# A change to a kernel

A Trainium2 kernel in Tile. Each change is traced through the code before it is run; then its result is given, and at the end why.

## The inputs

From the reference program:

~~~python
D_MODEL = 1024
BATCH = 1
SEQ = 256
DEPTH = 1
HEAD_DIM = 64
MIX_WIDTH = D_MODEL
WIDTH_A = MIX_WIDTH // 2
WIDTH_B = MIX_WIDTH - WIDTH_A
N_HEADS_A = WIDTH_A // HEAD_DIM
DIFF_V_DIM = 2 * HEAD_DIM
N_HEADS_B = WIDTH_B // DIFF_V_DIM
DILATED_PATTERNS = ((128, 1), (512, 4), (2048, 16))
D_FF = 2816
CONV_WIDTH = 3
NUM_BUCKETS = 32
MAX_DISTANCE = 2048
N_BIAS_HEADS = N_HEADS_A + N_HEADS_B
Q_BLOCK = 128
EPS = 1e-6
NEG = -1e30
PROJ_WIDTH = 3 * WIDTH_A + 2 * N_HEADS_B * 2 * HEAD_DIM + WIDTH_B
CTX_LEN = 256
GRID_W = 64
MIX_WIDTH_2 = D_MODEL
HY_WIDTH = MIX_WIDTH_2 // 2
HG_WIDTH = MIX_WIDTH_2 - HY_WIDTH
HG_HEADS = 4
HG_HEAD_DIM = HG_WIDTH // HG_HEADS
HY_ORDER = 2
HY_SHORT = 3
HY_BANDS = 16
HY_POS_DIM = 2 * HY_BANDS + 1
HY_FILTER_HIDDEN = 64
HY_DECAY_TARGET = 1e-2
HY_FAST_DECAY = 0.3
HY_SLOW_DECAY = 1.5
HY_WINDOW_SHIFT = 0.05
CHUNK = 64
N_EXPERTS = 16
CAPACITY_FACTOR = 2
EXPERT_FF = 2 * D_MODEL
IN_COLS = 3 * HY_WIDTH + 5 * HG_WIDTH
def setup_inputs(seed=0):
    out = dict(first_inputs(seed))
    for name, value in second_inputs(seed + 1).items():
        if name != "x":
            out[name + "_2"] = value
    return out
def setup_inputs(seed=0):
    import zlib
    import numpy as np
    out = dict(_drawn_inputs(seed))
    spreads = {}
    factors = {'norm1_g': 3.06,
     'q_norm_a': 7.298,
     'k_norm_a': 8.0,
     'q_norm_b': 6.647,
     'k_norm_b': 6.339,
     'lambda_k1': 7.873,
     'lambda_q2': 8.0,
     'lambda_k2': 8.0,
     'conv_b': 4.768,
     'ctx_2': 8.0,
     'c_ctx_2': 8.0,
     'ada_b_2': 3.243,
     'norm1_g_2': 3.586,
     'hy_conv_b_2': 8.0,
     'hy_freq1_2': 8.0,
     'hy_freq2_2': 8.0,
     'hy_norm_g_2': 6.25,
     'hg_lb_2': 8.0,
     'hg_norm_g_2': 8.0,
     'norm2_g_2': 6.467}
    for name, (base, spread) in spreads.items():
        noise = np.random.default_rng([zlib.crc32(name.encode()), seed]).standard_normal(out[name].shape)
        drawn = base * np.exp(spread * noise) if base else spread * noise
        out[name] = __import__('jax').numpy.asarray(drawn.astype(out[name].dtype))
    for name, factor in factors.items():
        out[name] = (out[name] * factor).astype(out[name].dtype)
    return out
~~~

## The kernel

This version passes the check below. Parts that the changes do not touch are left out, as marked.

~~~python
import math
from contextlib import ExitStack
import numpy as np
import concourse.bass as bass
import concourse.tile as tile
from concourse import mybir
F32 = mybir.dt.float32
F32R = mybir.dt.float32r
U8 = mybir.dt.uint8
I32 = mybir.dt.int32
AF = mybir.ActivationFunctionType
OP = mybir.AluOpType
PSUM = bass.MemoryType.PSUM
DRAM = bass.MemoryType.DRAM
D = 1024
S = 256
KT = D // 128
F1 = 2816
NE = 16
CAP = 32
FE = 2048
EPS = 1e-6
# ... lines 23 to 51 left out
def _constants():
    f32 = np.float32
    p = np.arange(128)
    ident = np.eye(128, dtype=f32)
# ... lines 56 to 83 left out
    win = (np.exp(-t * deltas[None, :]) + f32(0.05)).astype(f32)
    tt = np.arange(L)
    th = 2 * np.pi * ((np.outer(tt, tt)) % 512) / 512
    fc = np.cos(th)
# ... lines 88 to 91 left out
    ic = fc.T * wt
    is_ = fs.T * wt
    lay = lambda a: a.reshape(2, 128, -1).transpose(1, 0, 2).reshape(128, -1).astype(f32)
    c2 = [zT, lay(win), lay(fc), lay(fs)]
# ... lines 96 to 113 left out
def drive(main, *sides):
    done = [0] * len(sides)
    for i, f in enumerate(main):
        f()
        for j, (g, m) in enumerate(sides):
            while done[j] * len(main) < m * (i + 1):
# ... lines 120 to 126 stand in the diff
        self.keep = es.enter_context(tc.tile_pool(name="keep", bufs=1))
        self.ring = es.enter_context(tc.tile_pool(name="ring", bufs=1))
        self.ps = es.enter_context(tc.tile_pool(name="ps", bufs=1, space=PSUM))
        self.dr = es.enter_context(tc.tile_pool(name="dr", bufs=1, space=DRAM))
        self.nl = 0
        self.sin = None
        self.pool_share = 3
    def raw(self, name="raw"):
        return self.ring.tile([128, 1024], F32, name=name, tag="raw", bufs=self.NRAW)
    def w(self, name):
        return self.cross.tile([128, 512], F32R, name=name, tag="w", bufs=self.NW)
    def hx(self, name, dt=F32):
        return self.cross.tile([128, 1024], dt, name=name, tag="hx", bufs=8)
    def cx(self, name, dt=F32):
        return self.cross.tile([128, 1024], dt, name=name, tag="cx", bufs=3)
    def s4(self, name, dt=F32):
        return self.sb.tile([128, 1024], dt, name=name, tag="s4", bufs=self.NS4)
    def s2(self, name, dt=F32, tag="s2"):
        return self.sb.tile([128, 512], dt, name=name, tag=tag, bufs=self.NS2[tag])
    def n2(self, name, dt=F32):
        return self.nb.tile([128, 512], dt, name=name, tag="n2", bufs=self.NN2)
    def s1(self, name, tag="s1"):
        return self.sb.tile([128, 256], F32, name=name, tag=tag, bufs=self.NS1[tag])
    def tiny(self, name, n):
        return self.nb.tile([128, n], F32, name=name, tag=name, bufs=2)
    def yx(self, name, dt=F32):
        return self.keep.tile([128, 1024], dt, name=name, tag="yx", bufs=4)
    def bank(self, tag, name, bufs=1):
        return self.ps.tile([128, 512], F32, name=name, tag=tag, bufs=bufs)
    def mm(self, name="mm"):
        return self.bank("mm", name, 2)
    def pj(self, name="pj"):
        return self.bank("pj", name, 2)
    def acc(self, name):
        return [self.bank(f"b{i}", name) for i in range(4)]
# ... lines 162 to 181 left out
    def proj_T(self, w, c0, hn, ps):
        mm = self.nc.tensor.matmul
# ... lines 184 to 193 left out
    def proj_R(self, w, c0, hn, ps):
        mm = self.nc.tensor.matmul
# ... lines 196 to 205 left out
    def down(self, w, k0, xs, acc, first, last):
        nc = self.nc
        ws = []
        for kk in range(2):
            raw = self.raw()
# ... lines 211 to 232 left out
    def rsqrt_cols(self, x):
        v = self.nc.vector
        n = x.shape[1]
        y, a = self.tiny("ry", n), self.tiny("ra", n)
        v.tensor_scalar(y.bitcast(I32), x.bitcast(I32), 1, None, op0=OP.arith_shift_right)
        v.tensor_scalar(y.bitcast(I32), y.bitcast(I32), -1.0, float(0x5F3759DF), op0=OP.mult, op1=OP.add)
        for _ in range(3):
            v.scalar_tensor_tensor(a, y, -0.5, x, op0=OP.mult, op1=OP.mult)
            v.tensor_mul(a, a, y)
            v.scalar_tensor_tensor(y, a, 1.5, y, op0=OP.add, op1=OP.mult)
        return y
    def rsqrt(self, ms, y, a):
        nc = self.nc
        if self.sin is not None:
            with self.tc.issue_after(self.sin.ins):
                nc.scalar.preload_act_table_set("natural_log_exp_and_others")
                nc.scalar.activation(y, ms, AF.Ln, bias=self.eps)
            self.sin = None
        else:
            nc.scalar.activation(y, ms, AF.Ln, bias=self.eps)
        nc.scalar.activation(y, y, AF.Exp, scale=-0.5)
        nc.vector.scalar_tensor_tensor(a, ms, EPS, y, op0=OP.add, op1=OP.mult)
        nc.vector.scalar_tensor_tensor(a, a, -0.5, y, op0=OP.mult, op1=OP.mult)
        nc.vector.scalar_tensor_tensor(y, a, 1.5, y, op0=OP.add, op1=OP.mult)
        return y
# ... lines 258 to 265 left out
    def residual(self, acc, gate, logits=None):
# ... lines 267 to 269 left out
        else:
            ms = self.mm("ms")
# ... lines 272 to 295 left out
    def normed(self, ms):
        rs = self.n2("rs")
        self.rsqrt(ms[:, :256], rs[:, :256], rs[:, 256:])
        for b in range(4):
            x = self.n2("xs").rearrange("p (a b) -> p a b", a=2)
            self.nc.vector.tensor_tensor(out=x, in0=self.h[:, 2 * b:2 * b + 2, :],
                                         in1=rs[:, None, :256].to_broadcast([128, 2, 256]), op=OP.mult)
            yield x
# ... lines 304 to 319 left out
    def norm_part(self, of, gain, dst, i, extra=None, ps=None):
# ... lines 321 to 323 left out
        ms = ps or self.bank("b2", "nms")
        nc.tensor.matmul(ms, self.o128, o, start=True, stop=True)
        y = self.rsqrt(ms, y, a)
        nc.vector.scalar_tensor_tensor(o, of, gain, y, op0=OP.mult, op1=OP.mult)
        if extra is not None:
            nc.vector.tensor_tensor(out=o, in0=o, in1=extra, op=OP.mult)
        r, l = (x[:, 512 * i:512 * i + 512] for x in dst)
        self.split(o, r, l, nc.vector)
        return [(r[:, j * 256:j * 256 + 256], l[:, j * 256:j * 256 + 256]) for j in range(2)]
    def ada(self, w, stat, bias, c0, n, cols):
        nc = self.nc
        ps = self.bank("b1", "ada")
        for k in range(KT):
            for i in range(n // 2):
                raw = self.raw()
                nc.sync.dma_start(out=raw, in_=w[k * 128:k * 128 + 128, c0 + i * 1024:c0 + i * 1024 + 1024])
                for g in range(2):
                    q = 32 * (2 * i + g)
                    nc.tensor.matmul(ps[q:q + 32, :], stat[:, k, :], raw[:, g * 512:g * 512 + 512],
                                     start=k == 0, stop=k == KT - 1)
            if k < KT - 1:
                yield
        self.ada_cols(self.ada_rows(ps, n), "b1", bias, c0, n, cols)
        yield
    def ada_rows(self, ps, n):
        rows = self.n2("arow")[:32 * n]
        self.nc.scalar.activation(rows, ps[:32 * n], AF.Copy)
        return rows
    def ada_cols(self, rows, tag, bias, c0, n, cols):
        nc = self.nc
        tp = self.bank(tag, "adat", 2 if tag == "mm" else 1).rearrange("p (j r) -> p j r", j=4)
        for j in range(4):
            nc.tensor.transpose(tp[:, j, :32 * n], rows[:, j * 128:j * 128 + 128], self.ident[:32 * n, :32 * n])
        o = c0 // 128
        v4 = lambda x: x.rearrange("p (g j) -> p g j", g=n)
        for i, c in enumerate(cols):
            src = tp[:, :, :32 * n].rearrange("p j (g r) -> p g j r", g=n)[:, :, :, 16 * i]
            nc.vector.tensor_tensor(out=v4(c[:, o:o + 4 * n]), in0=src, in1=v4(self.v(bias, o, 4 * n)), op=OP.add)
    def ada_v(self, w, act, bias, c0, cols):
# ... lines 363 to 369 stand in the diff
            else:
                nc.vector.tensor_scalar(a, raw, act[:, 0:1], None, op0=OP.mult)
            if k < KT - 1:
                yield
        ps = self.mm("ada")
        for g in range(2):
# ... lines 376 to 380 left out
        self.ada_cols(rows, "mm", bias, c0, 2, [cols])
    def silu_rep(self, cols, name):
        nc = self.nc
        n = len(cols)
        st = self.mid.tile([128, KT, 32], F32, name=name)
        acts = []
        for i, c in enumerate(cols):
            a = self.mid.tile([128, KT], F32, name=f"{name}c{i}")
            acts.append(a)
            nc.scalar.activation(a, c, AF.Silu)
            w = 32 // n
            nc.vector.tensor_copy(st[:, :, i * w:(i + 1) * w], a[:, :, None].to_broadcast([128, KT, w]))
        return st, acts[0]
    def scale_cols(self, g, sc, name):
        o = self.keep.tile([128, 8], F32, name=name)
        self.nc.vector.scalar_tensor_tensor(o, sc, 1.0, g, op0=OP.add, op1=OP.mult)
        return o
    def adas(self):
        A = self.A
        w1, w2 = A["in_w_ada"][0], A["in_ada_w_2"][0]
        yield from self.ada(w2, self.st2, "ada_b_2", 0, 4, [self.mod2, self.mod2c])
# ... lines 402 to 409 left out
    def consts(self):
        nc, A, keep, cross = self.nc, self.A, self.keep, self.cross
# ... lines 412 to 414 left out
        self.ident = keep.tile([128, 128], F32, name="ident")
# ... lines 416 to 426 left out
        self.mod2 = keep.tile([128, 48], F32, name="mod2")
# ... lines 428 to 443 left out
        self.win = self.s4("win")
        nc.sync.dma_start(out=self.win, in_=A["in_k_c2"][:, 256:1280])
    def consts_2(self):
        nc, A = self.nc, self.A
# ... lines 448 to 451 left out
    def dft(self):
        c2 = self.s4("c2")
        self.nc.sync.dma_start(out=c2, in_=self.A["in_k_c2"][:, 1280:])
        self.fc = c2[:, :512].rearrange("p (t c) -> p t c", t=2)
        self.fs = c2[:, 512:].rearrange("p (t c) -> p t c", t=2)
    def late_consts(self):
        nc, A, cross = self.nc, self.A, self.cross
# ... lines 459 to 462 left out
        self.zero = self.mid.tile([128, 256], F32, name="zero")
        nc.vector.memset(self.zero, 0.0)
        a0, a1 = self.v("hg_lb_2", 0, 8), self.v("hg_lb_2", 8, 8)
        mx = self.tiny("mx", 8)
        nc.vector.tensor_max(mx, a0, a1)
        e0, e1 = self.tiny("e0", 8), self.tiny("e1", 8)
        nc.vector.tensor_sub(e0, a0, mx)
        nc.vector.tensor_sub(e1, a1, mx)
        with self.tc.issue_after(self.late.ins):
# ... lines 472 to 478 left out
        nc.vector.tensor_scalar(self.olb, self.lb, -1.0, 1.0, op0=OP.mult, op1=OP.add)
    def rel_bias_rows(self):
        nc, A = self.nc, self.A
# ... lines 482 to 485 left out
        ps = self.mm("rbps")
        nc.tensor.matmul(ps[:12, :], rb, oh, start=True, stop=True)
        sbt = self.s2("rbs", tag="bias")
        nc.vector.tensor_copy(sbt[:12], ps[:12])
        self.bias_d = self.dr.tile([12, 512], F32, name="bias_d")
# ... lines 491 to 497 stand in the diff
                k = 2 * b + j
                for t in range(2):
                    nc.tensor.transpose(ps[:, j, t * 128:t * 128 + 128], self.xrow[t][:, k * 128:k * 128 + 128], self.ident)
            nc.scalar.activation(self.h[:, 2 * b:2 * b + 2, :], ps, AF.Copy)
            self.squares(b, ms)
        return ms
    def sin_layer(self, ps, b, fr, out):
        nc = self.nc
        a, k = self.s1("sa"), self.s1("sk")
        nc.vector.tensor_scalar(a, ps, b, fr, op0=OP.add, op1=OP.mult)
        magic = 12582912.0
        nc.vector.tensor_scalar(k, a, 1.0 / (2 * math.pi), magic, op0=OP.mult, op1=OP.add)
        nc.vector.tensor_scalar(k, k, magic, None, op0=OP.subtract)
        c1 = 6.28125
        c2 = np.float32(2 * math.pi - c1)
        c2 = float((c2.view(np.uint32) & np.uint32(0xFFFFF000)).view(np.float32))
        c3 = 2 * math.pi - c1 - c2
        for cc in (c1, c2, c3):
            nc.vector.scalar_tensor_tensor(a, k, -cc, a, op0=OP.mult, op1=OP.add)
# ... lines 517 to 519 left out
    def filters(self):
        nc, A = self.nc, self.A
        hs = self.zT
        for i in range(2):
            ps = self.bank("b2", "fps")
            nc.tensor.matmul(ps[:, :256], self.w12[:, i * 128:i * 128 + 128], hs, start=True, stop=True)
            o = self.s1("fh")
            sin = self.sin_layer(ps[:, :256], self.v(f"hy_pos_b{i + 1}_2"), self.v(f"hy_freq{i + 1}_2"), o)
            hs = o
# ... lines 529 to 531 left out
        win = self.win.rearrange("p (t c) -> p t c", t=2)
        hw = []
        l1 = self.bank("b2", "l1")
        for t in range(2):
            x = [self.s4("hw").rearrange("p (d c) -> p d c", d=2) for _ in range(2)]
            hw.append(x)
            for od in range(4):
# ... lines 539 to 545 stand in the diff
            for od in range(4):
                ab = self.s2("ab", tag="sp")
                nc.scalar.activation(ab, x[od // 2][:, od % 2, :], AF.Abs)
                nc.tensor.matmul(l1[32 * od:32 * od + 32, :], self.one[:, :32], ab, start=t == 0, stop=t == 1)
            yield
        o2 = lambda x: x.rearrange("p (o c) -> p o c", o=2)
# ... lines 552 to 554 left out
        for o in range(2):
            sm, df = (self.s4(n).rearrange("p (t c) -> p t c", t=2) for n in ("fsum", "fdif"))
            for t in range(2):
                nc.gpsimd.tensor_tensor(out=sm[:, t], in0=hw[t][o][:, 0, :], in1=hw[t][o][:, 1, :], op=OP.add)
                nc.vector.tensor_tensor(out=df[:, t], in0=hw[t][o][:, 0, :], in1=hw[t][o][:, 1, :], op=OP.subtract)
            for f in range(2):
                fsl = slice(f * 128, f * 128 + 128)
                for m, src, dst in ((self.fc, sm, self.fA), (self.fs, df, self.fB)):
# ... lines 563 to 569 stand in the diff
        ps = self.bank("b0", "fny")
        for t in range(2):
            for o in range(2):
                nc.tensor.matmul(ps[32 * o:32 * o + 1, :], self.fs[:, t, 0:1], sums[o][:, t, :], start=t == 0, stop=t == 1)
        for o in range(2):
            nc.vector.tensor_copy(self.fB[0][0:1, o, :], ps[32 * o:32 * o + 1, :])
# ... lines 576 to 578 left out
        tp = self.bank("b2", "l1t").rearrange("p (j r) -> p j r", j=4)
        for j in range(4):
            nc.tensor.transpose(tp[:, j, :], l1s[:, j * 128:j * 128 + 128], self.ident)
        l1c = self.tiny("l1c", 16)
        nc.vector.tensor_copy(l1c.rearrange("p (j g) -> p j g", j=4),
                              tp.rearrange("p j (g r) -> p j g r", g=4)[:, :, :, 0])
# ... lines 585 to 587 left out
        nc.vector.tensor_scalar(self.finv, self.finv, EPS, None, op0=OP.add)
        nc.vector.reciprocal(self.finv, self.finv)
        yield
    def bias_tile(self, h):
        d = self.bias_d
        t = self.s2("bias", tag="bias")
        self.nc.sync.dma_start(out=t.rearrange("p (a b) -> p a b", a=2),
                               in_=bass.AP(tensor=d.tensor, offset=d.offset + 512 * h + 128,
                                           ap=[[1, 128], [-128, 2], [1, 256]]))
        return t
    def qk_norm(self, ps, gain, out, is_q):
        nc = self.nc
        pf = ps.rearrange("p a b -> p (a b)")
        x, y, a = (self.n2(n) for n in ("sq", "rsy", "rsa"))
        nc.scalar.activation(x, pf, AF.Square)
        ms = self.bank("b2", "qms")
        nc.tensor.matmul(ms, self.bd, x, start=True, stop=True)
        y = self.rsqrt(ms, y, a)
# ... lines 606 to 613 left out
    def softmax_unit(self, qz, kT, bias, gain=None, prev=None):
        nc = self.nc
        ps = self.mm("sc")
# ... lines 617 to 619 left out
        mn, sm, ri = (self.tiny(n, 2) for n in ("mn", "sm", "ri"))
# ... lines 621 to 624 left out
        for t in range(2):
            sl = slice(t * 256, t * 256 + 256)
            nc.scalar.activation(s[:, sl], s[:, sl], AF.Exp, bias=mn[:, t:t + 1], scale=-1.0,
                                 accum_out=sm[:, t:t + 1])
# ... lines 629 to 744 left out
    def out_proj(self, w, xs, gate, order=(0, 1, 2, 3), logits=None):
# ... lines 746 to 749 left out
    def ffn(self):
# ... lines 751 to 753 left out
        us, xs = {}, {}
        def up(i, half):
# ... lines 756 to 758 left out
            for m in range(2):
                ch = half * 22 + 2 * i + m
                nc.scalar.activation(u[:, m, :], ps[:, m, :], AF.Identity, bias=self.v("conv_b", ch),
                                     scale=self.v("conv_w", 44 + ch))
# ... lines 763 to 794 left out
        ps = self.pj("z").rearrange("p (a b) -> p a b", a=2)
# ... lines 796 to 798 left out
        ps = self.pj("i").rearrange("p (t c) -> p t c", t=2)
        self.proj_R(self.A["in_w_in_2"][0], 2048 + 256 * i, x, ps)
        self.nc.scalar.activation(v[:, :, i * 256:i * 256 + 256], ps, AF.Copy, scale=128.0 ** -0.5)
    def context(self):
        nc, A, v4 = self.nc, self.A, self.v4
# ... lines 804 to 808 left out
        for t in range(2):
# ... lines 810 to 813 left out
            m = self.tiny("ms1", 1)
            nc.vector.tensor_add(m, ss[:, 0:1], ss[:, 1:2])
            nc.vector.tensor_scalar(m, m, 1.0 / D, EPS, op0=OP.mult, op1=OP.add)
            nc.vector.tensor_scalar(cx[t], cx[t], self.rsqrt_cols(m), None, op0=OP.mult)
        yield
        hc = []
        for p in range(4):
            if p % 2 == 0:
                r, l = self.hx("hr", F32R), self.hx("hl", F32R)
            ps = self.bank("b3" if p % 2 else "b2", "tps").rearrange("p (k c) -> p k c", k=2)
            o = p % 2 * 512
            x = self.n2("xs").rearrange("p (a b) -> p a b", a=2)
            for j in range(2):
                k = 2 * p + j
                sl = slice(o + j * 256, o + j * 256 + 256)
                for t in range(2):
                    nc.tensor.transpose(ps[:, j, t * 128:t * 128 + 128], cx[t][:, k * 128:k * 128 + 128], self.ident)
                nc.scalar.activation(r[:, sl], ps[:, j, :], AF.Identity, bias=b1x[:, k:k + 1], scale=g1x[:, k:k + 1])
                nc.vector.tensor_scalar(x[:, j, :], ps[:, j, :], g1x[:, k:k + 1], b1x[:, k:k + 1],
                                        op0=OP.mult, op1=OP.add)
# ... lines 834 to 841 left out
        for d in range(2):
            fc, kc = v4(self.cx("fc")), v4(self.cx("kc"))
            for i in range(2):
                self.hg_z(hc, d, i, fc, kc)
                if i == 0:
                    yield
            for h in range(4):
                x = fc[:, h, ::-1] if d == 0 else fc[:, h, :]
# ... lines 850 to 856 stand in the diff
                ps = self.mm("kr")
                for h in range(4):
                    nc.tensor.transpose(ps[:, h * 128:h * 128 + 128], kc[:, h, t * 128:t * 128 + 128], self.ident)
                o = self.n2("krs")
                nc.scalar.activation(o, ps, AF.Copy)
                kr.append(o)
            st = self.mm("st")
            for h in range(4):
                sl = slice(h * 128, h * 128 + 128)
                for t in range(2):
                    nc.tensor.matmul(st[:, sl], kr[t][:, sl], V[:, t, sl], start=t == 0, stop=t == 1)
            so = self.mid.tile([128, 512], F32, name=f"S{d}")
            nc.vector.tensor_copy(so, st)
            self.St.append(so)
            yield
    def mix_proj(self):
# ... lines 873 to 875 left out
        def hyena_in(j, i):
# ... lines 877 to 879 left out
            ps = self.pj("hy").rearrange("p (a b) -> p a b", a=2)
            self.proj_T(w, 512 * j + 256 * i, self.hn, ps)
            for m in range(2):
# ... lines 883 to 886 left out
                nc.scalar.activation(o, ps[:, m, :], AF.Identity, bias=self.v("hy_conv_b_2", ch),
                                     scale=self.v("hy_conv_w_2", 12 + ch))
                nc.vector.scalar_tensor_tensor(o4[:, :, 1:], p4[:, :, :63], self.v("hy_conv_w_2", ch),
                                               o4[:, :, 1:], op0=OP.mult, op1=OP.add)
                nc.vector.scalar_tensor_tensor(o4[:, :, :63], p4[:, :, 1:], self.v("hy_conv_w_2", 24 + ch),
                                               o4[:, :, :63], op0=OP.mult, op1=OP.add)
# ... lines 893 to 968 left out
    def hyena(self):
# ... lines 970 to 974 left out
        ms = self.bank("b0", "hms")
# ... lines 976 to 980 left out
        ry, ra = self.s1("hry"), self.s1("hra")
        ry = self.rsqrt(ms[:, :256], ry, ra)
# ... lines 983 to 1006 left out
        for t, ps in scores(ks, q):
# ... lines 1008 to 1048 left out
    def scan_out(self):
        nc = self.nc
        yg = [self.yx("ygr", F32R), self.yx("ygl", F32R)]
        for i in range(2):
            ops = self.mm("hgo")
# ... lines 1054 to 1064 left out
    def router(self):
        nc = self.nc
        nc.sync.dma_start(out=self.rw, in_=self.A["in_router_w_2"][0].rearrange("(k p) e -> p k e", p=128))
        nc.sync.dma_start(out=self.iota, in_=self.A["in_k_c1"][:, 768:768 + CAP])
        self.a2 = self.scale_cols(self.v("norm2_g_2", 0, 8), self.mod2[:, 32:40], "a2")
        self.b2 = self.mod2[:, 24:32]
        rwb = self.n2("rwb")[:, :KT * NE]
        nc.vector.tensor_tensor(out=rwb.rearrange("p (k e) -> p k e", k=KT), in0=self.rw,
# ... lines 1073 to 1078 stand in the diff
        nc.vector.tensor_copy(self.lgb, ps[:, :NE])
        nc.vector.tensor_tensor(out=self.rw, in0=self.rw, in1=self.a2[:, :, None].to_broadcast([128, KT, NE]),
# ... lines 1081 to 1088 stand in the diff
        af = self.tiny("af", 2 * NE)
        for t in range(2):
            nc.vector.scalar_tensor_tensor(t3(af)[:, t], s3[:, t, :NE], rs[:, t:t + 1], self.lgb, op0=OP.mult, op1=OP.add)
        mx, sm = self.tiny("rmx", 2), self.tiny("rsm", 2)
        nc.vector.tensor_reduce(mx, t3(af), mybir.AxisListType.X, OP.max)
        nc.vector.tensor_tensor(out=t3(af), in0=t3(af), in1=mx[:, :, None].to_broadcast([128, 2, NE]), op=OP.subtract)
        nc.scalar.activation(af, af, AF.Exp)
        nc.vector.tensor_reduce(sm, t3(af), mybir.AxisListType.X, OP.add)
        nc.vector.reciprocal(sm, sm)
        nc.vector.tensor_tensor(out=t3(af), in0=t3(af), in1=sm[:, :, None].to_broadcast([128, 2, NE]), op=OP.mult)
        self.dbg("aff", af)
        tq = self.pj("aft")
        for t in range(2):
            nc.tensor.transpose(tq[:NE, t * 128:t * 128 + 128], af[:, t * NE:t * NE + NE], self.ident)
        wk = self.s1("wk")
        nc.vector.tensor_copy(wk[:NE], tq[:NE, :S])
        m8 = mo.tile([NE, 8], F32, name="m8")
        for _ in range(CAP // 8):
            nc.vector.max(m8, wk[:NE])
# ... lines 1108 to 1114 stand in the diff
            nc.tensor.transpose(ts[:, t * NE:t * NE + NE], cu[:NE, t * 128:t * 128 + 128], self.ident[:NE, :NE])
        sl = self.tiny("slot", 2 * NE)
        nc.vector.tensor_copy(sl, ts[:, :2 * NE])
        xr, xl = [], []
        for t in range(2):
            for hf in range(2):
                x, r, l = self.n2("xs"), self.w("xsr"), self.w("xsl")
                ps = self.mm("rps")
                with self.tc.issue_after(self.last_sum.ins):
                    for j in range(4):
                        nc.tensor.transpose(ps[:, j * 128:j * 128 + 128], self.h[:, 4 * hf + j, t * 128:t * 128 + 128],
                                            self.ident)
                nc.scalar.activation(r, ps, AF.Copy, scale=rs[:, t:t + 1])
                nc.scalar.activation(x, ps, AF.Copy, scale=rs[:, t:t + 1])
# ... lines 1129 to 1132 left out
        o3 = lambda x: x.rearrange("p (e s) -> p e s", e=NE)
        self.gt = mo.tile([128, 2, NE, CAP], F32, name="gt")
        for t in range(2):
            nc.vector.tensor_tensor(out=o3(oh[t]), in0=self.iota[:, None, :].to_broadcast([128, NE, CAP]),
                                    in1=t3(sl)[:, t, :, None].to_broadcast([128, NE, CAP]), op=OP.is_equal)
        for t in range(2):
            nc.gpsimd.tensor_tensor(out=self.gt[:, t], in0=o3(oh[t]).bitcast(F32),
                                    in1=t3(af)[:, t, :, None].to_broadcast([128, NE, CAP]), op=OP.mult)
        self.xg = []
        def gather(k):
# ... lines 1143 to 1145 left out
            ps = self.bank(f"b{k % 4}", "xgp")
# ... lines 1147 to 1151 left out
            if k % 2:
                nc.scalar.activation(self.xg[k], ps, AF.Identity, bias=b, scale=a)
            else:
                nc.vector.tensor_scalar(self.xg[k], ps, a, b, op0=OP.mult, op1=OP.add)
        return gather
    def stream(self):
        first = True
        while True:
            for f, n, m in ((self.raw, 2, self.NRAW // 2), (self.hx, 2, 4), (self.cx, 2, 1), (self.mwb, 1, self.NMB),
# ... lines 1161 to 1164 left out
    def mwb(self, name):
        return self.mo.tile([128, 2048], F32, name=name, tag="mwb", bufs=self.NMB)
    def wq(self, name):
        return self.cross.tile([128, 512], F32, name=name, tag="w", bufs=self.NW)
    def load(self, src):
        out = []
        for x in next(self.tiles):
            n = x.shape[1] // 512
            a = src(len(out), n)
            o = x.rearrange("p (k d) -> p k d", k=a.shape[1]) if len(a.shape) == 3 else x
            self.nc.sync.dma_start(out=o, in_=a)
            out += [x[:, i * 512:i * 512 + 512] for i in range(n)]
        return out
    def moe(self, gather):
# ... lines 1179 to 1187 stand in the diff
            for k in range(KT):
                if e == 0:
                    gather(k)
                for j, nm in enumerate(("in_exp_w1_2", "in_exp_w3_2")):
                    src = A[nm][0, e, k * 128:k * 128 + 128, :]
                    w = self.load(lambda q, n: src[:, q * 512:(q + n) * 512])
                    for g in range(4):
                        mm(ps[j][32 * g:32 * g + 32, :], self.xg[k][:, es], w[g], start=k == 0, stop=k == KT - 1)
# ... lines 1196 to 1202 stand in the diff
                nc.tensor.transpose(tp[:, j * 128:j * 128 + 128], ac[:, j * 128:j * 128 + 128], self.ident)
            at = self.n2("mat")
            nc.vector.tensor_copy(at, tp)
            sp = self.mm("msp")
            rep = self.s1("rep")
            for t in range(2):
                nc.vector.tensor_copy(rep[:, t * 128:t * 128 + 128].rearrange("p (c s) -> p c s", c=4),
                                      self.gt[:, t, e, None, :].to_broadcast([128, 4, CAP]))
                nc.tensor.transpose(sp[:, t * 128:t * 128 + 128], rep[:, t * 128:t * 128 + 128], self.ident)
            st = self.s1("mst")
            nc.scalar.activation(st, sp[:, :S], AF.Copy)
            w2 = A["in_exp_w2_2"][0, e].rearrange("(k p) d -> p k d", p=128)
            def fc2(yp, kt, rhs):
# ... lines 1216 to 1221 stand in the diff
                    def src(q, n):
                        k = 2 * c + q // 2
                        if n == 1:
                            return w2[:, k, q % 2 * 512:q % 2 * 512 + 512]
                        return w2[:, k] if n == 2 else w2[:, k:k + 2]
# ... lines 1227 to 1295 stand in the diff
        self.rw = self.keep.tile([128, KT, NE], F32, name="rw")
        self.iota = self.keep.tile([128, CAP], F32, name="iota")
        self.NN2, self.NS1 = 6, {"s1": 5}
        with pool("cross") as self.cross:
            self.nb = self.cross
            with pool("mid") as self.mid:
                with pool("attn") as self.sb:
# ... lines 1303 to 1307 left out
                    ada0 = self.ada(A["in_w_ada"][0], self.st1, "b_ada", 0, 4, [self.mod1])
                    next(ada0)
                    next(ada0)
                    ms = self.x_in()
                    self.dft()
                    next(ada0)
# ... lines 1314 to 1320 stand in the diff
                    self.hn = self.modulate(xs, g1, self.mod1[:, 0:8])
                    next(flt)
                    next(flt)
                    self.consts_2()
                    self.attn_start()
                    adas = self.adas()
# ... lines 1327 to 1335 left out
                    ms = self.out_proj(A["in_w_out"][0], self.oT, self.mod1[:, 16:24])
                    self.dbg("h1", self.h)
                with pool("ffn") as self.sb:
                    self.NS2 = {"s2": 8}
                    g2 = self.scale_cols(self.v("norm2_g", 0, 8), self.mod1[:, 32:40], "g2c")
                    self.hn = self.modulate(self.normed(ms), g2, self.mod1[:, 24:32])
# ... lines 1342 to 1347 left out
                    ms = self.residual(acc, self.mod1[:, 40:48])
                    with tc.issue_after(self.last_silu.ins):
                        nc.scalar.preload_act_table_set("natural_log_exp_and_others")
                    self.dbg("hb1", self.h)
                with pool("mix") as self.sb:
# ... lines 1353 to 1388 left out
def program(tc, A, out, dbg=None):
    with ExitStack() as es:
        Prog(tc, A, out, es, dbg).build()
def kernel(**inputs):
# ... lines 1393 to 1396 left out
    A = {n: nc.dram_tensor(n, a.shape, mybir.dt.from_np(a.dtype), kind="ExternalInput").ap()
# ... lines 1398 to 1403 left out
~~~

## The check

Each version is built for the chip and then run in the instruction-level simulator with its race detector on. The run must end, and the outputs must be finite and agree with the reference within bounds. A version can fail by a data race, a semaphore race, a deadlock, NaN or inf, wrong values, a read of memory that it has not written, or a refusal by the build. The simulator fills memory that was never written with NaN and refuses most reads of bytes that still belong to an earlier tile. Tile gives a tile its slot at its first write; tiles of one tag take their slots in the order in which the code first writes them, while other ready work may be reordered; a deadlock over slots is found when the kernel is built. The race detector takes semaphore waits and drains, with what follows from them, as order. Queue order serves between TensorE's matmuls and transposes, except in the row-tile case below; on another engine it does not order a compute instruction's write after an earlier compute instruction's read, whatever the distance. It also counts as data races, when nothing orders them, two engines on one PSUM bank and 32-partition quadrant, reads included; two matmuls from different row tiles of one tiling mode into one bank and quadrant; and two Pool instructions in which different Q7 cores both read or both write the same 16 partitions, the cores being counted from each operand's start partition. A wait on an engine's compute instruction covers its earlier compute instructions. Most reads of SBUF or PSUM bytes last written under another tensor's name are refused, padding included.

## Change 1, to the kernel above

~~~diff
--- before.py
+++ after.py
@@ -120,7 +120,7 @@
                 next(g, None)
                 done[j] += 1
 class Prog:
-    NRAW, NW, NMB = 7, 14, 7
+    NRAW, NW, NMB = 7, 13, 7
     def __init__(self, tc, A, out, es, dbg=None):
         self.tc, self.nc, self.A, self.out = tc, tc.nc, A, out
         self.dbg = dbg or (lambda name, ap: None)
@@ -363,7 +363,7 @@
         nc = self.nc
         a = self.sb.tile([128, 1024], F32, name="adav", tag="adav", bufs=2)
         for k in range(KT):
-            raw = self.raw()
+            raw = self.sb.tile([128, 1024], F32, name="adar", tag="adar", bufs=4)
             nc.sync.dma_start(out=raw, in_=w[k * 128:k * 128 + 128, c0:c0 + 1024])
             if k:
                 nc.vector.scalar_tensor_tensor(a, raw, act[:, k:k + 1], a, op0=OP.mult, op1=OP.add)
@@ -491,7 +491,7 @@
         nc.sync.dma_start(out=self.bias_d, in_=sbt[:12])
     def x_in(self):
         nc = self.nc
-        ms = self.bank("b0", "ms0")
+        ms = self.pj("ms0")
         for b in range(4):
             ps = self.mm("xps").rearrange("p (k c) -> p k c", k=2)
             for j in range(2):
@@ -539,7 +539,7 @@
                 ps = self.bank("b0" if od % 2 else "b3", "fw3")
                 nc.tensor.matmul(ps, hs[:, t * 128:t * 128 + 128],
                                  self.w3[od // 2][:, od % 2 * 512:od % 2 * 512 + 512], start=True, stop=True)
-                nc.vector.tensor_mul(x[od // 2][:, od % 2, :], ps, win[:, t, :])
+                self.windowed = nc.vector.tensor_mul(x[od // 2][:, od % 2, :], ps, win[:, t, :])
             if t == 0:
                 for o in range(2):
                     nc.vector.memset(x[o][0:1, 1, :], 0.0)
@@ -563,7 +563,10 @@
                     ps = self.bank("b0" if src is sm else "b3", "fsp")
                     for t in range(2):
                         nc.tensor.matmul(ps, m[:, t, fsl], src[:, t, :], start=t == 0, stop=t == 1)
-                    nc.scalar.activation(dst[f][:, o, :], ps, AF.Copy)
+                    if src is sm:
+                        nc.scalar.activation(dst[f][:, o, :], ps, AF.Copy)
+                    else:
+                        nc.vector.tensor_copy(dst[f][:, o, :], ps)
             sums.append(sm)
             if o == 0:
                 yield
@@ -850,7 +853,7 @@
                 nc.vector.tensor_tensor_scan(x, x, self.zero, 1.0, OP.mult, OP.add)
             lo, hi = slice(0, S - 1), slice(1, S)
             a, b = (lo, hi) if d == 0 else (hi, lo)
-            nc.gpsimd.tensor_tensor(out=kc[:, :, a], in0=kc[:, :, a], in1=fc[:, :, b], op=OP.mult)
+            nc.vector.tensor_tensor(out=kc[:, :, a], in0=kc[:, :, a], in1=fc[:, :, b], op=OP.mult)
             yield
             kr = []
             for t in range(2):
@@ -1073,6 +1076,12 @@
                                 in1=self.b2[:, :, None].to_broadcast([128, KT, NE]), op=OP.mult)
         sm = self.tiny("af", 2 * NE)[:, :NE]
         nc.vector.tensor_reduce(sm, rwb.rearrange("p (k e) -> p e k", k=KT), mybir.AxisListType.X, OP.add)
+        tp = self.pj("g4t")
+        nc.tensor.transpose(tp[:8, :128], self.mod2[:, 40:48], self.ident)
+        g8 = self.n2("g8")[:8, :128]
+        nc.vector.tensor_copy(g8, tp[:8, :128])
+        self.gated = self.dr.tile([8, 128], F32, name="gated")
+        nc.sync.dma_start(out=self.gated, in_=g8)
         ps = self.pj("lb")
         nc.tensor.matmul(ps[:, :NE], self.one, sm, start=True, stop=True)
         self.lgb = self.keep.tile([128, NE], F32, name="lgb")
@@ -1081,8 +1090,9 @@
                                 op=OP.mult)
     def route(self, sums):
         nc, mo = self.nc, self.mo
-        zero = mo.tile([NE, S], F32, name="zero16")
-        nc.vector.memset(zero, 0.0)
+        self.g4 = mo.tile([128, D], F32, name="g4")
+        d = self.gated
+        nc.sync.dma_start(out=self.g4, in_=bass.AP(tensor=d.tensor, offset=d.offset, ap=[[0, 128], [1, D]]))
         t3 = lambda x: x.rearrange("p (t e) -> p t e", t=2)
         s3 = t3(sums[:, :64])
         rs = self.rsqrt(s3[:, :, NE], self.tiny("ry", 2), self.tiny("ra", 2))
@@ -1108,7 +1118,7 @@
             nc.vector.match_replace(wk[:NE], m8, wk[:NE], -1.0)
         mk, cu = self.s1("mk"), self.s1("cu")
         nc.vector.tensor_scalar(mk[:NE], wk[:NE], 0.0, None, op0=OP.is_lt)
-        nc.vector.tensor_tensor_scan(cu[:NE], mk[:NE], zero, 0.0, OP.add, OP.add)
+        nc.vector.tensor_tensor_scan(cu[:NE], mk[:NE], mk[:NE], 0.0, OP.add, OP.max)
         nc.vector.tensor_mul(cu[:NE], cu[:NE], mk[:NE])
         ts = self.pj("slt")
         for t in range(2):
@@ -1179,9 +1189,9 @@
         nc, A = self.nc, self.A
         self.tiles = self.stream()
         mm = nc.tensor.matmul
-        def combine(st, ysb, h, e):
+        def combine(st, ysb, out, h, o, start, stop):
             for t in range(2):
-                mm(out[t][h], st[:, t * 128:t * 128 + 128], ysb, start=e == 0, stop=e == NE - 1)
+                mm(out[t][h][:, o:o + ysb.shape[1]], st[:, t * 128:t * 128 + 128], ysb, start=start, stop=stop)
         for e in range(NE):
             es = slice(e * CAP, e * CAP + CAP)
             ps = [self.pj("ma"), self.pj("mb")]
@@ -1196,7 +1206,7 @@
             if e == 0:
                 out = [[self.bank(f"b{2 * h + t}", "mo") for h in range(2)] for t in range(2)]
             sa, ac = self.n2("msa"), self.n2("mac")
-            nc.scalar.activation(sa, ps[0], AF.Silu)
+            silu = nc.scalar.activation(sa, ps[0], AF.Silu)
             nc.vector.tensor_mul(ac, sa, ps[1])
             tp = self.mm("mt")
             for j in range(4):
@@ -1216,6 +1226,10 @@
                 g, j = divmod(kt, 4)
                 mm(yp[32 * j:32 * j + 32, :], at[:, j * 128 + g * 32:j * 128 + g * 32 + 32], rhs,
                    start=kt < 4, stop=kt >= 12)
+            def gated(yp, c0, n):
+                ysb = self.n2("mys")[:, :n]
+                nc.vector.tensor_mul(ysb, yp[:, :n], self.g4[:, c0:c0 + n])
+                return ysb
             if e < NE - 1:
                 yp = [self.mm("my0"), self.mm("my1")]
                 for c in range(8):
@@ -1227,69 +1241,63 @@
                     w = self.load(src)
                     for q in range(4):
                         fc2(yp[q % 2], 2 * c + q // 2, w[q])
-                ysb = [self.n2("mys0"), self.n2("mys1")]
-                nc.scalar.activation(ysb[0], yp[0], AF.Copy)
-                nc.vector.tensor_copy(ysb[1], yp[1])
                 for h in range(2):
-                    combine(st, ysb[h], h, e)
+                    combine(st, gated(yp[h], 512 * h, 512), out, h, 0, e == 0, False)
             else:
-                for h in range(2):
-                    yp = self.mm(f"my{h}")
-                    for c in range(4):
-                        w = self.load(lambda q, n: w2[:, 4 * c + q:4 * c + q + n, h * 512:h * 512 + 512])
+                with self.tc.issue_after(silu.ins):
+                    nc.scalar.preload_act_table_set("natural_log_exp_and_others")
+                ends = []
+                for c0, n in ((0, 512), (512, 256), (768, 256)):
+                    yp = self.mm("my")
+                    per = 2048 // n
+                    for c in range(FE // 128 // per):
+                        m = per // 4
+                        w = self.load(lambda q, i: w2[:, per * c + m * q:per * c + m * (q + i), c0:c0 + n])
                         for q in range(4):
-                            fc2(yp, 4 * c + q, w[q])
-                    ysb = self.n2(f"mys{h}")
-                    nc.scalar.activation(ysb[:, :256], yp[:, :256], AF.Copy)
-                    nc.vector.tensor_copy(ysb[:, 256:], yp[:, 256:])
-                    combine(st, ysb, h, e)
-                    self.finish(h, out)
+                            for j in range(m):
+                                fc2(yp[:, :n], per * c + m * q + j, w[q][:, n * j:n * j + n])
+                        for f in ends:
+                            f()
+                        ends = []
+                    ysb = gated(yp, c0, n)
+                    def end(ysb=ysb, c0=c0, n=n):
+                        combine(st, ysb, out, c0 // 512, c0 % 512, False, c0 + n in (512, D))
+                        if c0 + n in (512, D):
+                            self.finish(c0 // 512, out)
+                    ends = [end]
+                ends[0]()
             if e == NE - 4:
-                self.rows_back()
-    def rows_back(self):
-        nc, A, mo = self.nc, self.A, self.mo
-        self.hrow = [self.hx("hrow") for t in range(2)]
-        for t in range(2):
-            for hf in range(2):
-                ps = self.mm("hps")
-                for j in range(4):
-                    nc.tensor.transpose(ps[:, j * 128:j * 128 + 128], self.h[:, 4 * hf + j, t * 128:t * 128 + 128],
-                                        self.ident)
-                nc.vector.tensor_copy(self.hrow[t][:, hf * 512:hf * 512 + 512], ps)
-        fgd = A["in_final_g_2"]
+                self.rows_back(out)
+    def rows_back(self, out):
+        nc = self.nc
+        for t in range(2):
+            for k in range(KT):
+                nc.tensor.matmul(out[t][k // 4][:, k % 4 * 128:k % 4 * 128 + 128], self.h[:, k, t * 128:t * 128 + 128],
+                                 self.ident, start=False, stop=False)
+        fgd = self.A["in_final_g_2"]
         self.fg = self.hx("fg")
         nc.sync.dma_start(out=self.fg, in_=bass.AP(tensor=fgd.tensor, offset=fgd.offset, ap=[[0, 128], [1, D]]))
-        tp = self.mm("g4t")
-        nc.tensor.transpose(tp[:8, :128], self.mod2[:, 40:48], self.ident)
-        g8 = mo.tile([8, 128], F32, name="g8")
-        nc.vector.tensor_copy(g8, tp[:8, :128])
-        d = self.dr.tile([8, 128], F32, name="gated")
-        nc.sync.dma_start(out=d, in_=g8)
-        self.g4 = self.hx("g4")
-        nc.sync.dma_start(out=self.g4, in_=bass.AP(tensor=d.tensor, offset=d.offset, ap=[[0, 128], [1, D]]))
-        self.fss = mo.tile([128, 4], F32, name="fss")
+        self.orow = [self.hx("orow") for t in range(2)]
+        self.hx("spare")
+        self.fss = self.mo.tile([128, 4], F32, name="fss")
     def finish(self, h, out):
         nc = self.nc
         hs = slice(h * 512, h * 512 + 512)
         for t in range(2):
-            x = self.hrow[t][:, hs]
-            tmp = self.n2("res")
-            nc.vector.tensor_mul(tmp, out[t][h], self.g4[:, hs])
-            (nc.vector if h else nc.gpsimd).tensor_tensor(out=x, in0=x, in1=tmp, op=OP.add)
-            nc.scalar.activation(tmp, x, AF.Square, accum_out=self.fss[:, 2 * t + h:2 * t + h + 1])
+            nc.scalar.activation(self.n2("res"), out[t][h], AF.Square, scale=1 / math.sqrt(D),
+                                 accum_out=self.fss[:, 2 * h + t:2 * h + t + 1])
             if h == 0:
-                nc.gpsimd.tensor_tensor(out=x, in0=x, in1=self.fg[:, hs], op=OP.mult)
+                nc.vector.tensor_mul(self.orow[t][:, hs], out[t][0], self.fg[:, hs])
         if h == 0:
             return
-        for t in range(2):
-            m = self.tiny("fm", 1)
-            nc.vector.tensor_add(m, self.fss[:, 2 * t:2 * t + 1], self.fss[:, 2 * t + 1:2 * t + 2])
-            nc.vector.tensor_scalar(m, m, 1.0 / D, EPS, op0=OP.mult, op1=OP.add)
-            rs = self.rsqrt_cols(m)
-            nc.scalar.activation(self.hrow[t][:, :512], self.hrow[t][:, :512], AF.Copy, scale=rs)
-            nc.vector.scalar_tensor_tensor(self.hrow[t][:, hs], self.hrow[t][:, hs], rs, self.fg[:, hs],
-                                           op0=OP.mult, op1=OP.mult)
-            nc.sync.dma_start(out=self.out[0, t * 128:t * 128 + 128, :], in_=self.hrow[t])
+        m = self.tiny("fm", 2)
+        nc.vector.tensor_add(m, self.fss[:, 0:2], self.fss[:, 2:4])
+        rs = self.rsqrt(m, self.tiny("ry", 2), self.tiny("ra", 2))
+        for t in range(2):
+            r = rs[:, t:t + 1]
+            nc.scalar.activation(self.orow[t][:, :512], self.orow[t][:, :512], AF.Copy, scale=r)
+            nc.vector.scalar_tensor_tensor(self.orow[t][:, hs], out[t][1], r, self.fg[:, hs], op0=OP.mult, op1=OP.mult)
+            nc.sync.dma_start(out=self.out[0, t * 128:t * 128 + 128, :], in_=self.orow[t])
     def build(self):
         A, tc, nc = self.A, self.tc, self.nc
         pool = lambda n: tc.tile_pool(name=n, bufs=1, reuse_waits="tile")
@@ -1314,7 +1322,8 @@
                     next(flt)
                     next(ada0)
                     next(flt)
-                    xs = list(self.normed(ms))
+                    with tc.issue_after(self.windowed.ins):
+                        xs = list(self.normed(ms))
                     for _ in ada0:
                         pass
                     g1 = self.scale_cols(self.v("norm1_g", 0, 8), self.mod1[:, 8:16], "g1c")
~~~

### Trace

1. The diff, in order.
   - `NW` goes from 14 to 13: tag `w`, 2048 bytes per slot.
   - `ada_v` loads into a new `adar` tag, 4 slots of 4096 bytes in `self.sb`.
   - `x_in` moves its sums from bank `b0` to `pj`.
   - `self.windowed` keeps the window multiply.
   - The `fB` copies move to VectorE.
   - The `kc` multiply moves from Pool to VectorE.
   - `router` makes the DRAM rows `gated`; `route` loads `g4` and drops `zero16`.
   - The scan takes `mk` twice with `OP.max`.
   - `combine` gets column ranges; `gated()` scales by `g4`.
   - The last expert runs three column segments.
   - `rows_back` accumulates `h` into `out`.
   - `finish` reads PSUM and uses `rsqrt`.
   - `normed` runs under `issue_after(self.windowed.ins)`.

2. `NW` and `adar`. At 13, tag `w` serves `route`: `xsr` and `xsl` over `t`, `hf` give 8 tiles. What `oh` takes is not printed; two more would make 10, within 13. How `stream` counts `w` is left out (1161-1164). Each `adar` tile is written whole by its DMA and read by one VectorE instruction of the same trip; trip k=4 reuses the slot of k=0, whose reader does not depend on later loads. No wait cycle. The 16 KiB sits in a pool whose total cannot be formed.

3. `ms0` in `pj` together with the `windowed` edge. Can the edge close a cycle? `normed` reads `ms`, and its VectorE instructions now queue behind the last window multiply traced. That multiply reads `fw3` in `b0` or `b3`, one buffer each. With `ms0` still in `b0`, `fw3` would wait for `normed` to release it while `normed` waited for `windowed`. The line `ms = self.pj("ms0")` removes that: `pj` has two buffers, and the printed filter and `ada` lines use `b0`-`b3`, not `pj`. `n2` demand from `normed` is `rs` plus four `xs`, five of six. The cycle does not form.

4. Is `self.windowed` set before its use? Two printed `next(flt)` precede. `filters` does its sine layers, then yields after each `t`. Lines 529-531 may hold yields: with none, these two calls trace both `t`; with one outside the loop, `t=0`; with one inside the loop, neither, unless further `next(flt)` stand in the lines left out. The first two cases set the attribute. The nested `issue_after(self.sin.ins)` concerns ScalarE only. The deciding line is left out; nothing printed contradicts it.

5. VectorE copies of `b3`. `nc.vector.tensor_copy(dst[f][:, o, :], ps)` has a PSUM source, which VectorE may read. The later row-0 write of `fB` is VectorE too, after it in program order, and Tile tracks that overlap. The `kc` multiply has two SBUF inputs on the same partitions; the output equals `in0` exactly, so it is an ordinary in-place form. The transposes wait on it through the tile.

6. `gated` rows. The transpose gives `tp[:8, :128]` from `mod2[:, 40:48]`; row j holds columns 128j to 128j+127, so the DRAM tile reads as 1024 consecutive gates. `g8` writes all 8×128 values. `route` reads it broadcast with `[[0,128],[1,D]]` through `d.tensor`, the tracked form `bias_tile` uses. Is `mod2[:, 40:48]` written before `router`? The router already reads 24:40. The calls filling 40:48 and the call of `router` are left out; this stays open and counts as residual risk. `pj` holds `tp` and `lb` in turn, each released by a copy.

7. The scan: state = max(mk + state, mk). With mk = 0,1,1,0 from 0: 0,1,2,2. Because the state is never negative, the maximum never changes the sum. `zero16` has no other printed reader.

8. Accumulation in `out`. For e=0, `combine(..., 0, True, False)` writes all 512 columns of each of four banks with start, so every bit is set. For e=1 to 14 start is False. After e=12, `rows_back` multiplies `h[:, k, t*128:...]` by `ident`: k=0..3 fill columns 0..511 of `out[t][0]`, k=4..7 those of `out[t][1]`. Does it add or overwrite? The Trainium skill's PSUM page says a matmul without `first_mm` adds where the bit is set; no other start touches `b0`-`b3` after e=0, since `gather` is used only at e=0 before `out` is written. The sum is h + Σ gate·y, the value the old `tmp` addition made.

9. The last expert. Segment (0,512): per=4, m=1, c=0..3, kt = 4c+q from 0 to 15. Segment (512,256): per=8, m=2, c=0..1; q=3, j=1, c=1 gives kt=15. A two-chunk load has shape [128,4,256] and the tile becomes `p (k d)` with k=4, so `w[q][:, 256j:...]` is block 2q+j. Start for kt<4 clears each of the four quadrants once. Loads number 4+2+2=8, as before. The delayed `end` binds `ysb`, `c0`, `n` by default. Segment one's end runs after the first trip of segment two, segment two's in segment three, the last outside the loop. Columns written: 0:512, then 0:256 and 256:512 of bank h=1. `finish(1)` comes after both.

10. Slots in the tail. `mm` holds two `my` tiles; the first is released by `gated`, a VectorE multiply with one PSUM and one SBUF input. In `hx`, `fg` holds a slot from e=12, while `orow` takes its two only at `finish(0)`. The wait there is for stream tiles read by earlier matmuls, so 8 slots suffice. `spare` is never accessed, so it takes no slot.

11. `finish`. ScalarE Square and VectorE multiply both read `out[t][0]`: a bank conflict? Tile orders two engines on one bank within a tensor, so the reads are serialised. Scale 1/√D gives Σx²/D; `fss` columns 2h+t, added as 0:2 and 2:4, give both `t`. `rsqrt` adds EPS itself through `self.eps` and the refinement, and `route` already calls it in this phase. `orow[:, :512]` is written by VectorE before ScalarE scales it, and `hs` fills the rest before the DMA.

12. In the MoE pool, `g4` adds 4096 bytes; `zero16`, `g8` and one `w` slot free 1024+512+2048. Net growth is 512 bytes.

13. Weighing. No fault follows from a printed line. Left open are space for `adar`, the order of `mod2[:, 40:48]`, and the yields before `windowed`. The riskiest new access is the identity accumulation into `out`, closed by `start=e == 0` having set every column's bits. The forecast is a pass.

Verdict before the run: it passes the check (chance of passing: 77 in 100).

### Result

The version passed the check.

## Why change 1 passed

A near version deadlocked:

~~~text
DeadlockException: Deadlock detected!
Tile fw3_222 (needed by I-223, InstMatmult from kernel.py::540) is waiting for a slot of tag 'b0' of pool 'ps' (bufs=1); all of that tag's slots are held by ms0_165.
Tile wr_573 (needed by I-575, InstActivation from kernel.py::168) is waiting for a slot of tag 'w' of pool 'cross' (bufs=14); all of that tag's slots are held by wl_429, wl_445, wl_461, wl_477, wl_526, wl_542, wl_558, wr_428, wr_444, wr_460, wr_476, wr_525, wr_541, wr_557.
[cut]
~~~

From that version to this one (the hunks that bear on the fault; 11 others are left out):

~~~diff
--- before.py
+++ after.py
@@ -492,5 +492,5 @@
     def x_in(self):
         nc = self.nc
-        ms = self.bank("b0", "ms0")
+        ms = self.pj("ms0")
         for b in range(4):
             ps = self.mm("xps").rearrange("p (k c) -> p k c", k=2)
~~~

The place most likely to break was the new edge on `normed`: `with tc.issue_after(self.windowed.ins):` puts its VectorE work behind the last window multiply traced. That multiply reads an `fw3` tile from `self.bank("b0" if od % 2 else "b3", "fw3")`, and tag `b0` has one buffer. `normed` is what reads `ms`.

In the near version `ms` came from `self.bank("b0", "ms0")`. `normed` had to wait for the multiply, the multiply for the `fw3` matmul, that matmul for the slot, and the slot for `normed` to finish with `ms0`. The message names the last links: `fw3_222` waits for tag `b0`, "held by ms0_165". The version that passed has `ms = self.pj("ms0")`, so `fw3` no longer waits for `ms0` and the ring is open.

The rule comes from the message: a tag's tile waits while all the tag's slots are held. No printed hunk between the two versions touches the `issue_after` edge, so it is taken to stand in both. The kernel before the change also had `ms0` in `b0`; the lack of that edge protected it, since `normed` could finish freely.

The second line, `wr_573` on tag `w`, is likely a consequence of the same stall: this version passes with 13 slots instead of 14.

On a chip. No chip run of this version is shown, and a pass in the simulator leaves that open.

The trace in hindsight. Step 3 decided it: it names the ring of `ms0`, `fw3`, `windowed` and `normed`, and the line that opens it, as the message confirms.

Step 10 holds in "`spare` is never accessed, so it takes no slot", since Tile gives a tile its slot at its first write. Step 12 is false: "one `w` slot free 1024+512+2048" as set against `g4` alone. The old `g4` was an `hx` tile and `fss` stands in both; within the pool `mo` the growth is 4096 − 1024 − 512 = 2560 bytes, since `w` belongs to `cross`. Across both pools it is 512.

Steps 2, 4 and 6 rested on left-out lines. The pass settles their doubts: space for `adar`, `windowed` set in time, and `mod2[:, 40:48]` written before its read.

To carry over. When an `issue_after` edge makes the reader of a single-buffer PSUM tile wait for another instruction, check whether that instruction's own input needs the same tag's slot.
